# A change to a kernel

A Trainium2 kernel in Tile. Each change is traced through the code before it is run; then its result is given, and at the end why.

## The inputs

From the reference program:

~~~python
D_MODEL = 1024
BATCH = 1
SEQ = 256
DEPTH = 1
GRID_W = 64
CTX_LEN = 256
HG_DIM = 128
HG_WIDTH = D_MODEL // 2
HG_HEADS = HG_WIDTH // HG_DIM
MLP_WIDTH = D_MODEL - HG_WIDTH
MLP_HEADS = 4
MLP_DIM = MLP_WIDTH // MLP_HEADS
MLP_CHUNK = 128
SCAN_CHUNK = 32
MIX_WIDTH = HG_WIDTH + MLP_WIDTH
PROJ_WIDTH = 5 * HG_WIDTH + 2 * MLP_WIDTH
D_FF = 2816
CONV_W = 3
EPS = 1e-6
PLE_DIM = 256
BRANCH_WIDTH = D_MODEL // 2
N_BRANCH = 3
FOX_HEAD_DIM = 64
FOX_HEADS = BRANCH_WIDTH // FOX_HEAD_DIM
FOX_WIDTH = FOX_HEADS * FOX_HEAD_DIM
FOX_BLOCK = 128
SC_WIDTH = BRANCH_WIDTH
SC_KERNEL = 3
DN_HEAD_DIM = 128
DN_HEADS = BRANCH_WIDTH // DN_HEAD_DIM
DN_WIDTH = DN_HEADS * DN_HEAD_DIM
DN_CONV = 4
DN_CHUNK = 64
D_FF_2 = 128 * ((8 * D_MODEL // 3 + 127) // 128)
FFN_CONV = 3
IN_SIZES = (3 * FOX_WIDTH, FOX_HEADS, 3 * SC_WIDTH, 3 * DN_WIDTH, DN_HEADS, DN_HEADS, DN_WIDTH, N_BRANCH * D_MODEL)
IN_WIDTH = sum(IN_SIZES)
_drawn_inputs = setup_inputs
def setup_inputs(seed=0):
    out = dict(first_inputs(seed))
    for name, value in second_inputs(seed + 1).items():
        if name != "x":
            out[name + "_2"] = value
    return out
def setup_inputs(seed=0):
    import zlib
    import numpy as np
    out = dict(_drawn_inputs(seed))
    spreads = {}
    factors = {'ctx': 8.0,
     'c_ctx': 8.0,
     'hg_norm': 2.909,
     'sgu_norm_g': 2.85,
     'sgu_norm_b': 8.0,
     'b_spatial': 2.812,
     'conv_b': 8.0,
     'g_mix_2': 2.927,
     'fox_q_gain_2': 132.15,
     'fox_k_gain_2': 200.0,
     'dn_norm_gain_2': 34.179,
     'g_ffn_2': 14.934,
     'g_ple_2': 200.0,
     'w_ple_gate_2': 24.336,
     'p_2': 8.0,
     'b_fox_f_2': 6.396,
     'w_ple_2': 8.0}
    for name, (base, spread) in spreads.items():
        noise = np.random.default_rng([zlib.crc32(name.encode()), seed]).standard_normal(out[name].shape)
        drawn = base * np.exp(spread * noise) if base else spread * noise
        out[name] = __import__('jax').numpy.asarray(drawn.astype(out[name].dtype))
    for name, factor in factors.items():
        out[name] = (out[name] * factor).astype(out[name].dtype)
    return out
~~~

## The kernel

This version passes the check below. Parts that the changes do not touch are left out, as marked.

~~~python
from itertools import chain
import numpy as np
import concourse.bass as bass
from concourse import mybir
F32 = mybir.dt.float32
F32R = mybir.dt.float32r
I32 = mybir.dt.int32
AF = mybir.ActivationFunctionType
ALU = mybir.AluOpType
AX = mybir.AxisListType
PSUM = bass.MemoryType.PSUM
EPS = 1e-6
# ... lines 13 to 19 left out
VEC = {}
# ... lines 21 to 36 left out
    at = lambda name, n=128, i=0: t[:, CST[name] + i : CST[name] + i + n]
# ... lines 38 to 58 left out
def interleave(main, fill, ratio=1.0):
    owed = 0.0
    alive = True
    for _ in main:
        owed += ratio
        while alive and owed >= 1.0:
            owed -= 1.0
            alive = next(fill, StopIteration) is not StopIteration
    for _ in fill:
        pass
class Net:
# ... lines 70 to 74 left out
    def plan_weights(self):
# ... lines 76 to 81 left out
        for j, n in enumerate(self.ada_after):
# ... lines 83 to 86 left out
            for _ in range(n):
                i = next(ada)
# ... lines 89 to 119 left out
        self.raw, self.split = {}, {}
# ... lines 121 to 125 left out
    def _load(self):
        key, ap, _ = self.plan[self.loaded]
        n = ap.shape[1]
        t = self.place.pop(key)() if key in self.place else self.wraw.tile([128, n], F32, tag="raw", name="raw")
        self.nc.sync.dma_start(t[:], ap)
        self.raw[key] = t
# ... lines 132 to 134 left out
    def _split(self):
# ... lines 136 to 139 left out
        if sp:
# ... lines 141 to 147 left out
            for at in range(0, n, 1024):
                c = slice(at, min(n, at + 1024))
                more = self.extra is not None and key[0] in self.extra[0] and key[1] % 2
                whi, wlo = self.extra[1:] if more else (self.whi, self.wlo)
# ... lines 152 to 175 left out
        mm = self.nc.tensor.matmul
        mm(ps, wh, xh, start=start, stop=False)
        mm(ps, wl, xh, start=False, stop=False)
        mm(ps, wh, xl, start=False, stop=stop)
# ... lines 180 to 188 left out
    def product(self, ps, parts, b0, K, xh, xl, tok=slice(0, 256)):
# ... lines 190 to 192 left out
    def panel(self, key, xh, xl, look=1):
        parts = self.weights(key, look)
        ps = self.pm.tile([128, 2, 256], F32, tag="mm", name="ps")
# ... lines 196 to 203 left out
    def two_wide(self, keys, xh, xl, n, mid):
        parts = [self.weights(key, 2 - i) for i, key in enumerate(keys)]
        ps = [[self.pm.tile([128, n], F32, tag="mm", name="psw") for _ in range(2)] for _ in keys]
# ... lines 207 to 218 left out
    def two_panels(self, keys, xh, xl, mid=None):
        parts = [self.weights(key, 2 - i) for i, key in enumerate(keys)]
        ps = [self.pm.tile([128, 2, 256], F32, tag="mm", name="ps") for _ in keys]
# ... lines 222 to 234 left out
    def panels(self, name, n, xh, xl):
        first = self.two_panels([(name, 0), (name, 1)], xh, xl)
        for j in range(n):
            yield j, first[j] if j < 2 else self.panel((name, j), xh, xl)
    def tokens(self, parts, xh, xl, b):
        ps = self.pm.tile([128, 256], F32, tag="mm", name="psv")
# ... lines 241 to 261 left out
    def token_sums(self, acc):
        st = self.pc.tile([128, 2], F32, tag="ch", name="st")
# ... lines 264 to 268 left out
    def rstd(self, acc, n):
        r = self.small.tile([128, 2], F32, tag="rstd", name="r")
        self.rsqrt(r[:], self.token_sums(acc)[:], n)
        return r
    def factor(self, acc, func=None):
        r = self.rstd(acc, 1024)
        if func is not None:
            self.table(func, r[:, 0:1])
        return self.keep(self.spread(r))
    def keep(self, ps):
        t = self.small.tile([128, 256], F32, tag="bcs", name="bcs", bufs=1)
        self.nc.scalar.copy(t[:], ps[:])
        return t
    def spread(self, cols):
        nc = self.nc
        dg = self.small.tile([128, 256], F32, tag="diag", name="dg", bufs=1)
        for b in range(2):
            nc.vector.tensor_scalar(dg[:, b * 128 : b * 128 + 128], self.eye, cols[:, b : b + 1], None, ALU.mult)
        ps = self.pc.tile([128, 256], F32, tag="ch", name="bc")
        nc.tensor.matmul(ps[:], self.ones, dg[:], start=True, stop=True)
        return ps
    def square_add(self, acc, x, first, gain=1.0, pool=None):
        nc = self.nc
        if first:
# ... lines 293 to 297 left out
    def hilo(self, hi, lo, x, by=None):
        self.nc.scalar.copy(hi, x)
        (by or self.nc.vector).tensor_tensor(lo, x, hi.bitcast(F32), ALU.subtract)
    def norm_split(self, x, bc, gain, hh, hl, shift=None, ks=range(8)):
        nc = self.nc
        for k in ks:
            h = self.small.tile([128, 256], F32, tag="h", name="h")
            nc.vector.scalar_tensor_tensor(h[:], x[:, k], gain[:, k : k + 1], bc[:], ALU.mult, ALU.mult)
            if shift is None:
                self.hilo(hh[:, k], hl[:, k], h[:])
            else:
                sh = shift[:, k : k + 1]
                nc.scalar.activation(hh[:, k], h[:], AF.Identity, bias=sh)
                nc.vector.scalar_tensor_tensor(hl[:, k], h[:], sh, hh[:, k].bitcast(F32), ALU.add, ALU.subtract)
    def build(self):
        tc, nc, A = self.tc, self.nc, self.A
        from contextlib import ExitStack
        with ExitStack() as es:
# ... lines 316 to 320 left out
            self.hp = pool("h", 1)
            self.extra = None
            self.pm, self.pc = pool("pm", 4, space=PSUM), pool("pc", 4, space=PSUM)
            self.plan_weights()
            x = self.res.tile([128, 8, 256], F32, tag="x", name="x")
            nc.sync.dma_start(x[:].rearrange("p k t -> p (k t)"), A["xT"])
            vec = self.cpool.tile([128, NV], F32, name="vec")
            first = VEC["norm_ffn"]
            nc.sync.dma_start(vec[:, 0:first], A["vec"][:, 0:first])
            self.V = lambda name, n, at=0: vec[:, VEC[name] + at : VEC[name] + at + n]
            cst = self.cpool.tile([128, NC], F32, name="cst")
            nc.sync.dma_start(cst[:, 0:272], A["cst"][:, 0:272])
            self.also["in1", 3] = [(vec[:, first:NV], A["vec"][:, first:NV]), (cst[:, 272:NC], A["cst"][:, 272:NC])]
            C = lambda name, n=128: cst[:, CST[name] : CST[name] + n]
            self.eye, self.ones, self.low, self.triu = C("eye"), C("ones"), C("low"), C("triu")
            self.ones_low = C("ones", 256)
            self.lev = lambda n: C("lev6") if n == 6 else cst[:, CST["lev"] + 64 * n : CST["lev"] + 64 * n + 64]
            self.eye_c = cst[:, CST["lev"] + 384 : CST["lev"] + 448]
            self.ind = cst[:, CST["ind"] : CST["ind"] + 64]
            self.fold = cst[:, CST["fold"] : CST["fold"] + 16]
            self.eps = self.cpool.tile([128, 1], F32, name="eps")
            nc.vector.memset(self.eps[:], EPS)
            self.rows = self.cpool.tile([128, NR], F32, name="rows")
            self.also["in1", 6] = [(self.rows[:], A["rows"])]
            self.mod = self.cpool.tile([128, 48], F32, name="mod")
            x1 = self.mixer1(x)
            x2 = self.ffn1(x1)
            x3 = self.mixer2(x2)
            with tc.tile_pool(name="ple", bufs=1) as P, tc.tile_pool(name="plew", bufs=2) as W2:
                p = P.tile([128, 2, 256], F32, name="p")
                nc.scalar.dma_start(p[:].rearrange("p k t -> p (k t)"), A["pT"])
                ph = P.tile([128, 2, 256], F32R, name="ph")
                pl = P.tile([128, 2, 256], F32R, name="pl")
                self.hilo(ph[:], pl[:], p[:])
                x4 = self.ffn2(x3)
                self.ple(x4, P, W2, ph, pl)
    def mixer1(self, x):
        tc, nc, A, V = self.tc, self.nc, self.A, self.V
        ctxp = tc.tile_pool(name="mix1", bufs=1)
        P = ctxp.__enter__()
        work = tc.tile_pool(name="mix1w", bufs=2)
        W2 = work.__enter__()
        ctx = []
        def ctx_tile():
            ctx.append(P.tile([128, 8, 256], F32, tag="ctx", name="ctx"))
            return ctx[0][:].rearrange("p k t -> p (k t)")
        self.also["in1", 2] = [(ctx_tile, A["ctxT"])]
        sgu = P.tile([128, 1024], F32, name="sgu")
        wsp = P.tile([128, 4, 128], F32, name="wsp")
        bsp = P.tile([1, 512], F32, name="bsp")
        bs = P.tile([33, 512], F32R, name="bs")
        nc.gpsimd.memset(bs[:].bitcast(F32), 0.0)
        one = P.tile([33, 128], F32R, name="one")
        nc.gpsimd.memset(one[:].bitcast(F32), 1.0)
        self.also["in1", 5] = [(sgu[:], A["sgu"]), (wsp[:].rearrange("p h q -> p (h q)"), A["w_sp"]), (bsp[:], A["b_sp"])]
        self.home["in1", 1] = [[(P, "gv"), (P, "ug")], [(P, "S"), (P, "f1")]]
        for k, tag in enumerate(("K", "Kc", "vt", "ctx")):
            self.place["ada", k] = lambda tag=tag: P.tile([128, 2048], F32, tag=tag, name="ada0")
        cs = P.tile([128, 8, 32], F32, name="cs")
        nc.vector.memset(cs[:], 0.0)
        self.table(AF.Silu, self.eps[:])
        def squares(t):
            acc = [self.small.tile([128, 256], F32, tag="acc", name="acc") for _ in range(2)]
            for k in range(8):
                self.square_add(acc[k % 2][:], t[:, k], k < 2, 1.0, W2)
            return acc
        def ada0(t):
            w = self.weights(("ada", t), t < 7) if t else w0
            ps = self.pc.tile([128, 256], F32, tag="ch", name="psa")
            for k in range(8):
                j = 32 * (k % 4)
                nc.tensor.matmul(ps[j : j + 32], cs[:, k], w[:, 256 * k : 256 * k + 256], start=k < 4, stop=k >= 4, tile_position=(0, j))
            r = W2.tile([128, 256], F32, tag="w", name="adar", bufs=5)
            nc.scalar.copy(r[:], ps[:])
            yield
            pt = self.pc.tile([128, 2, 2], F32, tag="ch", name="pta")
            for m in range(2):
                nc.tensor.matmul(pt[:, m], r[:, 128 * m : 128 * m + 128], self.fold[:, 0:2], start=True, stop=True)
            nc.vector.tensor_tensor(view(modc[:, 0, t : t + 1], [[16, 2], [8, 2]]), view(pt[:, 0, 0:1], [[1, 2], [2, 2]]),
                                    view(V("b_ada", 1, t), [[0, 2], [8, 2]]), ALU.add)
            a = view(A1[:, 0, t : t + 1], [[8, 2]])
            nc.vector.scalar_tensor_tensor(a, view(modc[:, 0, 8 + t : 9 + t], [[16, 2]]), 1.0, bcol(V("norm_mix", 1, t), 2), ALU.add, ALU.mult)
        def ada(g):
            ps = self.pm.tile([128, 512], F32, tag="mm", name="psa")
            for k in range(8):
                w = self.weights(("ada", 8 * g + k))
                for j in range(4):
                    nc.tensor.matmul(ps[32 * j : 32 * j + 32], cs[:, k], w[:, 512 * j : 512 * j + 512],
                                     start=k == 0, stop=k == 7, tile_position=(0, 32 * j))
                if k < 7:
                    yield
            r = W2.tile([128, 512], F32, tag="w", name="adar", bufs=5)
            nc.scalar.copy(r[:], ps[:])
            pt = self.pc.tile([128, 4, 4], F32, tag="ch", name="pta")
            for m in range(4):
                nc.tensor.matmul(pt[:, m], r[:, 128 * m : 128 * m + 128], view(self.eye, [[32, 4]]), start=True, stop=True)
            nc.vector.tensor_tensor(self.mod[:, 16 * g : 16 * g + 16].rearrange("p (j m) -> p m j", j=4), pt[:],
                                    V("b_ada", 16, 16 * g).rearrange("p (j m) -> p m j", j=4), ALU.add)
            yield
        modc = P.tile([128, 2, 16], F32, name="modc")
        A1 = P.tile([128, 2, 8], F32, name="A1")
        hh, hl = self.pair(0)
        hc, lc = self.pair(1)
        def gates(j):
            g, d = divmod(j - 2, 2)
            f = fs[g]
            parts = self.weights(("in1", j))
            tiles = [self.pm.tile([128, 512], F32, tag="mm", name="psf") for _ in range(2)]
            for c, h, l in ((slice(0, 256), hh, hl), (slice(256, 512), hc, lc)):
                for m in range(2):
                    self.product(tiles[m][:, c], parts, 8 * m, 8, h, l)
                yield
            for m, ps in enumerate(tiles):
                at = (2 * g + m) * 256
                c = slice(at, at + 256)
                nc.scalar.activation(f[:, d, m * 256 : m * 256 + 256], ps[:, 0:256], AF.Sigmoid)
                nc.scalar.activation(K[:, d, c], ps[:, 0:256], AF.Sigmoid, scale=-1.0)
                fc = W2.tile([128, 256], F32, tag="fc", name="fc")
                nc.scalar.activation(fc[:], ps[:, 256:512], AF.Sigmoid)
                nc.scalar.activation(Kc[:, d, c], ps[:, 256:512], AF.Sigmoid, scale=-1.0)
                if d == 0:
                    rev = view(fc[:, 255:256], [[-1, 256]])
                    nc.vector.tensor_tensor_scan(rev, rev, rev, 1.0, ALU.mult, ALU.min)
                    nc.vector.tensor_tensor(Kc[:, d, at : at + 255], Kc[:, d, at : at + 255], fc[:, 1:256], ALU.mult)
                else:
                    nc.vector.tensor_tensor_scan(fc[:], fc[:], fc[:], 1.0, ALU.mult, ALU.min)
                    nc.vector.tensor_tensor(Kc[:, d, at + 1 : at + 256], Kc[:, d, at + 1 : at + 256], fc[:, 0:255], ALU.mult)
        def queries(g, ps):
            sg = W2.tile([128, 2, 256], F32, tag="w", name="sg", bufs=5)
            nc.scalar.activation(sg[:], ps[:], AF.Sigmoid)
            q = qt[:, g * 512 : g * 512 + 512]
            nc.vector.scalar_tensor_tensor(q, ps[:].rearrange("p a b -> p (a b)"), HD,
                                           sg[:].rearrange("p a b -> p (a b)"), ALU.mult, ALU.mult)
        def values(j, dst, blocks, func):
            parts = self.weights(("in1", j))
            half = (j % 2) * 256
            for b in range(blocks):
                ps = self.tokens(parts, hh, hl, b) if b < 2 else self.tokens(parts, hc, lc, b - 2)
                nc.scalar.activation(dst[:, b, half : half + 256], ps[:], func)
        def gla(g):
            at = g * 512
            f = fs[g]
            q = qt[:, at : at + 512]
            sg = S[:, 4 * g : 4 * g + 4]
            mul = lambda o, a, b: nc.vector.tensor_tensor(o, a, b, ALU.mult)
            ksum = W2.tile([128, 512], F32, tag="w", name="ksum", bufs=5)
            nc.vector.tensor_tensor(ksum[:], K[:, 0, at : at + 512], K[:, 1, at : at + 512], ALU.add)
            ps = self.pc.tile([128, 4, 128], F32, tag="ch", name="pss")
            for i in range(4):
                c = slice(i * 128, i * 128 + 128)
                nc.tensor.matmul(ps[:, i], ksum[:, c], q[:, c], start=True, stop=True)
            mul(sg, ps[:], view(self.eye, [[0, 4], [1, 128]]))
            mul(Q[:, 0, at : at + 512], q, f[:, 1])
            mul(Q[:, 1, at : at + 512], q, f[:, 0])
            yield
            tot = [f[:, 0], f[:, 1]]
            for n in range(8):
                B = 1 << n
                nb = 512 // (2 * B)
                kx = W2.tile([128, 512], F32, tag="w", name="kx", bufs=5)
                nc.scalar.copy(view(kx[:, 0:1], [[2 * B, nb], [B, 2], [1, B]]),
                               view(K[:, 0, at : at + 1], [[2 * B, nb], [1024 + B, 2], [1, B]]))
                ps = self.pc.tile([128, 4, 128], F32, tag="ch", name="pss")
                for i in range(4):
                    if n < 7:
                        qa = view(Q[:, 0, at + 128 * i : at + 128 * i + 1], [[2 * B, 64 // B], [1024 + B, 2], [1, B]])
                    elif i % 2 == 0:
# ... lines 488 to 515 left out
        def outputs(g):
            st = self.pc.tile([128, 2, 2], F32, tag="ch", name="ost")
            for h in (2 * g, 2 * g + 1):
                at = h * 256
                sc = W2.tile([128, 2, 256], F32, tag="w", name="sc", bufs=5)
                ps = self.pc.tile([128, 2, 256], F32, tag="ch", name="psc")
# ... lines 522 to 527 left out
                po = self.pc.tile([128, 256], F32, tag="ch", name="po")
# ... lines 529 to 541 left out
        def heads(g):
# ... lines 543 to 545 left out
            for i in range(2):
# ... lines 547 to 549 left out
                bc = self.spread(r[:, 2 * i : 2 * i + 2])
# ... lines 551 to 563 left out
        def spatial():
            self.hilo(bs[0:1], bs[32:33], bsp[:])
            for b in range(2):
# ... lines 567 to 582 left out
                ps = self.pc.tile([128, 4, 128], F32, tag="ch", name="psz")
# ... lines 584 to 591 left out
        def more(j):
            for _ in range(self.ada_after[j]):
                next(later)
        def fill():
            for j in (8, 9):
                values(j, gv, 2, AF.Gelu)
                more(j)
                yield
            for j in (10, 11):
                ugates(j)
                more(j)
                yield
            sp = spatial()
            for j in (12, 13):
                for _ in range(2):
                    next(sp, None)
                zgates(j)
                yield
        def fill0():
            for j in (4, 5):
                for _ in gates(j):
                    pass
                more(j)
                yield
            for j in (6, 7):
                values(j, vt, 4, AF.Copy)
                more(j)
                yield
        def main1():
            o = outputs(0)
            for i, _ in enumerate(gla(1)):
                if i % 4 == 1:
                    next(o, None)
                yield
            yield from o
            yield from outputs(1)
        EN = mybir.EngineType
        mods = [ada0(t) for t in range(8)]
        pq = [self.pm.tile([128, 2, 256], F32, tag="mm", name="ps") for _ in range(2)]
        def row_block(k, j):
            for m in range(2):
                wh, wl = self.block(parts[j], 8 * m + k)
                self.mm3(pq[j][:, m], wh, wl, hh[:, k], hl[:, k], k == 0 and m == 0, k == 7 and m == 1)
        with tc.manual_schedule(engines={EN.PE, EN.Activation, EN.DVE}):
            warm = W2.tile([128, 256], F32, tag="w", name="warm", bufs=5)
            nc.vector.memset(warm[:], 0.0)
            def busy(n):
                ps = self.pc.tile([128, 256], F32, tag="ch", name="psw")
                for _ in range(n):
                    nc.tensor.matmul(ps[:], warm[:, 0:128], warm[:], start=True, stop=True)
            busy(8)
            acc = squares(x)
            nc.scalar.activation(cs[:, :, 0], V("c", 8), AF.Silu)
            nc.scalar.activation(cs[:, :, 1], V("c_ctx", 8), AF.Silu)
            r = self.rstd(acc, 1024)
            self.put_off = []
            w0 = self.weights(("ada", 0), 3)
            (h0, l0), (h1, l1), (h2, l2), (h3, l3) = self.put_off
            self.put_off = None
            parts = [self.weights(("in1", j), 2 - j) for j in range(2)]
            h0()
            next(mods[0])
            bcx = self.keep(self.spread(r))
            l0()
            next(mods[0], None)
            busy(4)
            h1()
            self.norm_split(x, bcx, A1[:, 0], hh, hl, modc[:, 0, 0:8], [0])
            l1()
            row_block(0, 0)
            next(mods[1])
            h2()
            l2()
            h3()
            l3()
            row_block(0, 1)
        with tc.manual_schedule(engines={EN.PE}):
            steps = [[("m", 1), ("m", 2), ("m", 2), ("m", 3), ("x", 1)]]
            for n in range(4, 8):
                steps.append([("m", n - 1), ("m", n), ("x", n - 2)])
            steps.append([("m", 7), ("x", 6), ("x", 7)])
            for kind, k in chain(*steps):
                if kind == "m":
                    next(mods[k], None)
                else:
                    self.norm_split(x, bcx, A1[:, 0], hh, hl, modc[:, 0, 0:8], [k])
                    for j in range(2):
                        row_block(k, j)
        self.dump("modc", modc[:])
        fs = [P.tile([128, 2, 512], F32, tag=f"f{g}", name="f") for g in range(2)]
        K = P.tile([128, 2, 1024], F32, tag="K", name="K")
        Kc = P.tile([128, 2, 1024], F32, tag="Kc", name="Kc")
        Q = P.tile([128, 2, 1024], F32, tag="ctx", name="Q")
        qt = P.tile([128, 1024], F32, tag="qt", name="qt")
        vt = P.tile([128, 4, 512], F32, tag="vt", name="vt")
        gv = P.tile([128, 2, 512], F32, tag="gv", name="gv")
        ug = P.tile([128, 4, 256], F32, tag="ug", name="ug")
        S = P.tile([128, 8, 128], F32, tag="S", name="S")
        Sx, oT = [], []
        for g in range(2):
            so = P.tile([128, 8, 128], F32, tag=f"f{g}", name="so")
            Sx.append(so[:, 0:4])
            oT.append(so[:, 4:8].rearrange("p (h b) t -> p h (b t)", h=2))
# ... lines 695 to 709 stand in the diff
            heads(g)
        self.dump("mod", self.mod[:, 16:48])
        x1 = self.res.tile([128, 8, 256], F32, tag="x", name="x1")
        acc = self.small.tile([128, 256], F32, tag="acc", name="acc", bufs=2)
        A2 = self.small.tile([128, 8], F32, tag="A2", name="A2", bufs=1)
        nc.vector.scalar_tensor_tensor(A2[:], self.mod[:, 32:40], 1.0, V("norm_ffn", 8), ALU.add, ALU.mult)
        g = self.pair(0, 258)
        sh = view(self.mod[:, 24:25], [[1, 8], [0, 2]])
        nc.scalar.copy(g[0][:, :, 256:258], sh)
        nc.vector.tensor_tensor(g[1][:, :, 256:258], sh, g[0][:, :, 256:258].bitcast(F32), ALU.subtract)
        for j, ps in self.panels("out1", 4, mh, ml):
            for m in range(2):
                i = 2 * j + m
                nc.vector.scalar_tensor_tensor(x1[:, i], ps[:, m], self.mod[:, 16 + i : 17 + i], x[:, i], ALU.mult, ALU.add)
                self.square_add(acc[:], x1[:, i], i == 0)
                self.pre(g, i, x1[:, i], A2[:, i : i + 1])
            if j == 0:
                self.table(AF.Sqrt, x1[:, 0, 0:1])
        self.acc, self.g, self.A2 = acc, g, A2
        self.dump("x1", x1[:])
        work.__exit__(None, None, None)
        ctxp.__exit__(None, None, None)
        return x1
    def head_norm(self, o, s, hh, hl):
        nc = self.nc
        st = self.pc.tile([4, 256], F32, tag="ch", name="hst")
        for h in range(4):
            sq = self.small.tile([128, 256], F32, tag="sq", name="sq")
            nc.scalar.activation(sq[:], o[h], AF.Square)
            nc.tensor.matmul(st[:], self.ind[:, 15 - h : 19 - h], sq[:], start=h == 0, stop=h == 3)
        r = self.small.tile([4, 256], F32, tag="hrs", name="hrs", bufs=1)
        nc.scalar.activation(r[:], st[:], AF.Sqrt, bias=self.eps[0:4], scale=1.0 / 128)
        nc.vector.reciprocal(r[:], r[:])
        self.hilo(self.rr[0:4], self.rr[32:36], r[:])
        yield
        for h in range(4):
            nc.vector.tensor_tensor(o[h], o[h], s[:, h], ALU.mult)
        for h in range(4):
            bc = self.pc.tile([128, 256], F32, tag="ch", name="hbc")
            nc.tensor.matmul(bc[:], bcol(self.pick[:, h : h + 1], 128), self.rr[:], start=True, stop=True)
            t = self.small.tile([128, 256], F32, tag="h", name="h")
            nc.vector.tensor_tensor(t[:], o[h], bc[:], ALU.mult)
            self.hilo(hh[:, h], hl[:, h], t[:])
    def ffn1(self, x1):
        tc, nc, V = self.tc, self.nc, self.V
        x2 = self.res.tile([128, 8, 256], F32, tag="x", name="x2")
        with (tc.tile_pool(name="ffn1", bufs=1) as P, tc.tile_pool(name="ffn1w", bufs=2) as W2,
              tc.tile_pool(name="ffn1h", bufs=4) as xhi, tc.tile_pool(name="ffn1l", bufs=4) as xlo):
            self.extra = ("up1",), xhi, xlo
            ah = P.tile([128, 22, 256], F32R, name="ah")
            al = P.tile([128, 22, 256], F32R, name="al")
            def gated(j, a, g, ba=None):
                g = g.rearrange("p (r c) -> p r c", r=4)
                acc = W2.tile([128, 4, 64], F32, tag="cacc", name="cacc")
                w = lambda i: V("conv_w", 1, 9 * j + i)
                nc.scalar.activation(acc[:], g, AF.Identity, bias=V("conv_b", 1, j), scale=w(4))
                for dy in (-1, 0, 1):
                    for dx in (-1, 0, 1):
                        if dx == 0 and dy == 0:
                            continue
                        r0, r1 = max(0, -dy), min(4, 4 - dy)
                        c0, c1 = max(0, -dx), min(64, 64 - dx)
                        o = acc[:, r0:r1, c0:c1]
                        nc.vector.scalar_tensor_tensor(o, g[:, r0 + dy : r1 + dy, c0 + dx : c1 + dx],
                                                       w((dy + 1) * 3 + dx + 1), o, ALU.mult, ALU.add)
                nc.scalar.activation(acc[:], acc[:], AF.Gelu)
                t = W2.tile([128, 256], F32, tag="prod", name="prod")
                u = acc[:].rearrange("p r c -> p (r c)")
                if ba is None:
                    nc.vector.tensor_tensor(t[:], a, u, ALU.mult)
                else:
                    nc.vector.scalar_tensor_tensor(t[:], a, ba, u, ALU.add, ALU.mult)
                self.hilo(ah[:, j], al[:, j], t[:], nc.gpsimd)
            hh, hl = self.pair(1)
            bcs = []
            def norm():
                bcs.append(self.factor(self.acc, AF.Gelu))
                self.norm_split(x1, bcs[0], self.A2, hh, hl, self.mod[:, 24:32])
            ps = self.two_wide([("up1", 0), ("up1", 1)], *self.g, 258, norm)
            bc = bcs[0]
# ... lines 790 to 802 left out
            acc = [self.small.tile([128, 256], F32, tag="acc", name="acc", bufs=2) for _ in range(2)]
# ... lines 804 to 815 left out
    def between(self, x2):
        nc, V = self.nc, self.V
        r, r2, v1, v2, t = (self.small.tile([128, 2], F32, tag=t, name=t) for t in ("rstd", "rstd2", "rv", "rv2", "rt"))
# ... lines 819 to 823 left out
        both = self.keep(self.spread(r2))
        xb = self.res.tile([128, 8, 256], F32, tag="x", name="xb")
        def finish():
            t = self.small.tile([128, 2], F32, tag="rt", name="rt")
            self.rsqrt_of(r[:], v1, t)
            bc = self.spread(r)
# ... lines 830 to 833 left out
    def down(self, key, ah, al):
        parts = None
        for m in range(8):
            ps = self.pm.tile([128, 256], F32, tag="mm", name="psd")
# ... lines 838 to 844 left out
    def mixer2(self, x2):
# ... lines 846 to 853 left out
        first = next(qk_panels)
        x, both, finish = self.between(x2)
        hh, hl = self.pair(1)
        self.norm_split(x2, both, self.gain, hh, hl)
# ... lines 858 to 870 left out
        st = self.pc.tile([16, 256], F32, tag="ch", name="fst")
        for j, ps in chain([first], qk_panels):
# ... lines 873 to 880 left out
        ps = self.pm.tile([32, 256], F32, tag="mm", name="pss")
# ... lines 882 to 886 left out
        pt = self.pm.tile([128, 2, 16], F32, tag="mm", name="pst")
# ... lines 888 to 921 left out
        pf = self.pc.tile([8, 256], F32, tag="ch", name="pf")
# ... lines 923 to 937 left out
        for i in range(8):
            b = self.pc.tile([128, 256], F32, tag="ch", name="fbc")
# ... lines 940 to 954 left out
        dst_ = self.pc.tile([8, 256], F32, tag="ch", name="dst")
# ... lines 956 to 973 left out
        for i in range(8):
            b = self.pc.tile([128, 256], F32, tag="ch", name="dbc")
# ... lines 976 to 981 left out
        def fox():
# ... lines 983 to 985 left out
            def scores(h):
# ... lines 987 to 991 left out
                ps = self.pc.tile([128, 384], F32, tag="ch", name="fps")
# ... lines 993 to 1009 left out
            def turn(h):
                pr = soft.pop(h)
                pT = self.pc.tile([128, 384], F32, tag="ch", name="pT")
# ... lines 1013 to 1017 left out
            def outs(h):
                pq = turned.pop(h)
                rw = slice(64 * (h % 2), 64 * (h % 2) + 64)
                if h % 2 == 0:
                    done["py"] = self.pc.tile([128, 256], F32, tag="ch", name="py")
# ... lines 1023 to 1046 left out
        mm = nc.tensor.matmul
        def delta_scores(h):
# ... lines 1049 to 1052 left out
            ps = self.pc.tile([128, 384], F32, tag="ch", name="dps")
# ... lines 1054 to 1061 left out
            pk = self.pc.tile([128, 384], F32, tag="ch", name="pk")
# ... lines 1063 to 1070 left out
            pq = self.pc.tile([128, 384], F32, tag="ch", name="pq")
# ... lines 1072 to 1074 left out
            pv = self.pc.tile([128, 2, 128], F32, tag="ch", name="pv")
# ... lines 1076 to 1078 left out
        def delta_inverse(g, Yf, XTc):
# ... lines 1080 to 1083 left out
            bank = lambda name: self.pc.tile([128, 4, 64], F32, tag="ch", name=name)
# ... lines 1085 to 1124 left out
        def delta_out(U, od):
            ps = lambda: self.pc.tile([128, 4, 128], F32, tag="ch", name="pu")
# ... lines 1127 to 1140 left out
            for h in range(4):
                po = self.pc.tile([128, 256], F32, tag="ch", name="dpo")
# ... lines 1143 to 1145 left out
        def delta():
# ... lines 1147 to 1154 left out
            while gs:
                for g in list(gs):
                    if next(g, StopIteration) is StopIteration:
# ... lines 1158 to 1169 left out
        def branch(t):
# ... lines 1171 to 1174 left out
            gates = []
            if t == 2:
                gates = done["gates"]
            for half in range(2):
                if t < 2:
                    gates = []
                    for j in range(2):
                        yield from gate(20 + 4 * t + 2 * half + j, gates)
                parts = self.weights(("br2", 2 * t + half))
                for pr in range(2):
                    ps = self.pm.tile([128, 2, 256], F32, tag="mm", name="psb")
# ... lines 1186 to 1188 left out
                    g = gates[pr if t < 2 else 2 * half + pr]
# ... lines 1190 to 1205 left out
        def fill():
# ... lines 1207 to 1233 left out
            done["gates"] = []
            for j in range(28, 32):
                yield from gate(j, done["gates"])
        def main():
            d, f = delta(), fox()
            while True:
                a = next(d, StopIteration)
                b = next(f, StopIteration)
# ... lines 1242 to 1246 left out
        for _ in branch(2):
            pass
# ... lines 1249 to 1253 left out
        for j, ps in self.panels("o2", 4, gh, gl):
# ... lines 1255 to 1266 left out
    def ffn2(self, x3):
        tc, nc, V = self.tc, self.nc, self.V
        x4 = self.res.tile([128, 8, 256], F32, tag="x", name="x4")
        with (tc.tile_pool(name="ffn2", bufs=1) as P, tc.tile_pool(name="ffn2w", bufs=2) as W2):
# ... lines 1271 to 1286 left out
            def norm():
                bcs.append(self.factor(self.acc, AF.Silu))
                self.norm_split(x3, bcs[0], V("g_ffn", 8), hh, hl)
# ... lines 1290 to 1309 left out
    def ple(self, x4, P, W2, ph, pl):
# ... lines 1311 to 1313 left out
        for j in range(4):
            ps = self.pm.tile([128, 2, 256], F32, tag="mm", name="psp")
# ... lines 1316 to 1319 left out
        for j, ps in self.panels("pg", 4, *self.g):
# ... lines 1321 to 1327 left out
def arrays_of(i):
# ... lines 1329 to 1366 left out
    at = [0]
# ... lines 1368 to 1370 left out
    gates = col(7).reshape(1024, 3, 1024)[:, [1, 0, 2]].reshape(1024, 3072)
    w_in2 = np.concatenate([col(0), col(3), col(2), col(6), gates], axis=1)
    w_in2s = np.concatenate([col(1), col(5), col(4)], axis=1)
    br = np.concatenate([panels(i["w_branch_2"][0, n], 512) for n in (1, 0, 2)])
    a = {
        "vec": np.concatenate([vec[k] for k in VEC], axis=1), "cst": constants(),
        "rows": np.concatenate([row(v) for v in rows], axis=1), "sgu": np.concatenate([row(v) for v in sgu], axis=1),
        "xT": act(i["x"][0]), "ctxT": act(i["ctx"][0]), "pT": act(i["p_2"][0, 0]),
# ... lines 1379 to 1398 left out
~~~

## The check

Each version is built for the chip and then run in the instruction-level simulator with its race detector on. The run must end, and the outputs must be finite and agree with the reference within bounds. A version can fail by a data race, a semaphore race, a deadlock, NaN or inf, wrong values, a read of memory that it has not written, or a refusal by the build. The simulator fills memory that was never written with NaN and refuses most reads of bytes that still belong to an earlier tile. Tile gives a tile its slot at its first write; tiles of one tag take their slots in the order in which the code first writes them, while other ready work may be reordered; a deadlock over slots is found when the kernel is built. The race detector takes semaphore waits and drains, with what follows from them, as order. Queue order serves between TensorE's matmuls and transposes, except in the row-tile case below; on another engine it does not order a compute instruction's write after an earlier compute instruction's read, whatever the distance. It also counts as data races, when nothing orders them, two engines on one PSUM bank and 32-partition quadrant, reads included; two matmuls from different row tiles of one tiling mode into one bank and quadrant; and two Pool instructions in which different Q7 cores both read or both write the same 16 partitions, the cores being counted from each operand's start partition. A wait on an engine's compute instruction covers its earlier compute instructions. Most reads of SBUF or PSUM bytes last written under another tensor's name are refused, padding included.

## Change 1, to the kernel above

~~~diff
--- before.py
+++ after.py
@@ -695,15 +695,18 @@
         sz = P.tile([128, 4, 256], F32, tag="qt", name="sz")
         for g in range(2):
             queries(g, pq[g])
-        self.norm_split(ctx[0], self.keep(self.spread(self.rstd(squares(ctx[0]), 1024))), A1[:, 1], hc, lc, modc[:, 1, 0:8])
         later = chain(ada(1), ada(2))
-        first = [gates(2), gates(3)]
-        for g in first:
-            next(g)
-        for j in (2, 3):
-            for _ in first[j - 2]:
-                pass
-            more(j)
+        with tc.manual_schedule(engines={EN.PE}):
+            first = [gates(2), gates(3)]
+            next(first[0])
+            r = self.rstd(squares(ctx[0]), 1024)
+            next(first[1])
+            self.norm_split(ctx[0], self.keep(self.spread(r)), A1[:, 1], hc, lc, modc[:, 1, 0:8])
+            for g in first:
+                next(later)
+                next(later)
+                for _ in g:
+                    pass
         interleave(gla(0), fill0(), 0.6)
         interleave(main1(), fill(), 0.4)
         for g in range(2):
~~~

### Trace

1. The diff has one hunk, after `queries(g, pq[g])`.
 - Removed: the one-line `self.norm_split(ctx[0], ...)` ahead of the gates. It touches tags "acc", "w" or its like, "rstd", "diag", "bcs", "h", and one "ch" bank each for `st` and `bc`.
 - Kept in place: `later = chain(ada(1), ada(2))`.
 - Added: `with tc.manual_schedule(engines={EN.PE})` around everything up to the end of both gates.
 - Changed order: first half of gates(2), `squares`/`rstd` of the context, first half of gates(3), `norm_split` into `hc`, `lc`.
 - Changed fill: `more(2)` after gates(2) and `more(3)` after gates(3) become two `next(later)` before each second half. This touches PSUM tag "mm" and the weight plan.

2. Who writes the moved operands? `gates(j)` runs its first trip with `(slice(0, 256), hh, hl)`. `hh` and `hl` were filled for k = 0 to 7 by the earlier `norm_split(x, ...)` calls. In `gates(j)`, `hc` and `lc` are read only in the second trip, `(slice(256, 512), hc, lc)`, and the new `norm_split(ctx[0], ...)` stands before any second trip in the code. No unwritten read arises there.

3. Is `ctx[0]` present? `ctx_tile` appends when the DMA tied to `self.also["in1", 2]` is placed. The earlier version used `ctx[0]` before `weights(("in1", 2))`. Now it is used after `next(first[0])`, which calls those weights. The use is therefore later than before, and `Q`, the next tile of tag "ctx", is written only in `gla(0)`, after the block. The context lifetime closes.

4. `A1[:, 1]` and `modc[:, 1, 0:8]` are written in `ada0(t)` for t = 0 to 7. `steps` ends with `("m", 7)` twice in all, once in n = 7 and once in the tail, so `mods[7]` has been run through. The scale and shift for the context exist before the new place of `norm_split`.

5. The "ch" banks: `self.pc` has 4. `token_sums` takes one for `st`, read by `rsqrt`. `spread` takes one for `bc`, read by the copy in `keep`. The consumers are on ScalarE or VectorE and depend on no later TensorE work. PE reaches the `token_sums` matmuls after the first half of gates(2), and those need only the squares of the context. Nothing circular is printed there.

6. The "mm" banks: `self.pm` is `pool("pm", 4, space=PSUM)`. A `[128, 2, 256]` F32 tile is 2 x 256 x 4 = 2048 bytes per partition, one bank. A `[128, 512]` F32 tile is also 2048 bytes, one bank. All carry tag "mm", so 4 slots serve them all. By code order of first writes:
 - `pq[0]`, `pq[1]`: slots 0 and 1, live from `row_block` until `queries(0, ...)` and `queries(1, ...)` have read them.
 - gates(2): `tiles = [... for _ in range(2)]`, both written in the first trip, m = 0 and m = 1: slots 2 and 3.
 - gates(3): two more, both written in its first trip. They need slots 0 and 1, which `queries` releases through ScalarE's Sigmoid and VectorE's `scalar_tensor_tensor`. Neither of those needs later PE work, so these first writes proceed.

 After `next(first[1])` all four slots hold gate tiles, and each has only columns 0:256 written.

7. What comes next on PE? The first trip of `for g in first:` runs `next(later)`. That starts `ada(1)`: `ps = self.pm.tile([128, 512], F32, tag="mm", name="psa")`, then k = 0 fetches `self.weights(("ada", 8))` and issues four matmuls into `ps[32 * j : 32 * j + 32]` for j = 0 to 3. These are the first writes of a fifth "mm" tile. The second `next(later)` issues k = 1 into it. Only after these does `for _ in g` resume gates(2) with `hc`, `lc`.

8. Can a slot be free for the fifth tile at that point? The oldest holder is `tiles[0]` of gates(2). Its release needs all of its accessors. Two of them are the products on `tiles[0][:, 256:512]` in the second trip, and after these come the four activations that read `ps[:, 0:256]` and `ps[:, 256:512]`. The ScalarE readers are traced only after both trips: `for m, ps in enumerate(tiles)` follows the `for c, h, l` loop. Gates(3) has the same shape, and its second trip is later still. So every one of the four slots waits on a PE instruction that the code places behind the ada matmul.

9. Could the scheduler move the second half of gates(2) ahead? Outside a manual block ready work may be reordered, and the second trip makes no first write of a tag, so the first-write order would not stop it. The new block names PE in `tc.manual_schedule(engines={EN.PE})`, and the earlier code uses the same form to hold a hand-written interleave of PE work. The queue order of PE is then the traced order: ada(1) k = 0, ada(1) k = 1, gates(2) second half. The Trainium skill's TensorE page states that matmuls start and complete in program order and that only weight loads are pulled ahead, so the engine does not escape either.

10. The cycle, written out: the ada(1) k = 0 matmul waits for an "mm" slot; the slot waits for the release of a gate tile; the release waits for the gates' second trip on PE; that trip stands behind the ada(1) matmul. No semaphore value or timing changes this. It does not depend on how fast `queries` finishes, since those slots are already spent on gates(3).

11. Did the earlier order avoid it? There gates(2) was run to its end, giving back two banks once its activations were done, before any `more(j)` could start `ada(1)`. At most 4 were live at that first write plus a waiting tile whose predecessors were all earlier in the code. The new order takes away exactly that property.

12. Remaining places. `self.ada_after` decides how many ada keys stand after the `in1` keys of gates(2) and gates(3) in the plan. Its values and the body of `weights` are left out, so whether 2 and 2 match the plan is not decided here. `r` of tag "rstd" is read by `spread` soon after, with no other "rstd" tile between. The first trips of gates use disjoint columns of each bank from the second; the start flags inside `product` are left out but that function is unchanged, and each call sequence into a given bank keeps its order. The K and Kc writes stay after the `ada0` tiles of those tags.

13. Weighing: the slot cycle of steps 6 to 10 is on every schedule, because five "mm" tiles are demanded of four banks with the PE order fixed. It would be met while the kernel is built, before any simulated access. The unseen weight plan could only add a second fault. The forecast is a deadlock over the PSUM slots of tag "mm".

Verdict before the run: it deadlocks (chance of passing: 4 in 100).

### Result

The version deadlocked.

~~~text
DeadlockException: Deadlock detected!
Tile raw_299 (needed by I-300, InstDMACopy from kernel.py::130) is waiting for a slot of tag 'raw' (without tag= or offset=, a tile's tag is its name) of pool 'wraw' (bufs=3); all of that tag's slots are held by raw_206, raw_250, raw_281.
Tile psa_708 (needed by I-709, InstMatmult from kernel.py::408) is waiting for a slot of tag 'mm' of pool 'pm' (bufs=4); all of that tag's slots are held by psf_533, psf_534, psf_619, psf_620.
If the tiles on a line above must be live at the same time, raise bufs= for their tag or give some of them another tag.
  line 1398, in kernel: with _tile.TileContext(nc) as tc:
~~~

## Trying a fix

Steps 6 to 10 found it: `psa_708` of I-709, the first `ada(1)` matmul, wants a fifth "mm" slot while `psf_533`, `psf_534` (gates(2)) and `psf_619`, `psf_620` (gates(3)) await second trips behind it on PE. The `raw_299` line, for I-300, is likely a companion wait. The repair must finish gates(2) before `ada(1)` starts.

~~~diff
--- before.py
+++ after.py
@@ -703,9 +703,8 @@
             next(first[1])
             self.norm_split(ctx[0], self.keep(self.spread(r)), A1[:, 1], hc, lc, modc[:, 1, 0:8])
-            for g in first:
-                next(later)
-                next(later)
+            for j, g in zip((2, 3), first):
                 for _ in g:
                     pass
+                more(j)
         interleave(gla(0), fill0(), 0.6)
         interleave(main1(), fill(), 0.4)
~~~

Gates(2) now ends before `ada(1)` first writes: its activations return two of four banks, so at most gates(3)'s two and one ada bank stay live. `more(j)` restores the counts and the weight-call order of the passing kernel. The manual block and the split context work stay. The risk left is the `raw` wait, should it be a separate fault under fixed PE order; the unchanged weight order makes that unlikely. Chance of passing: 86 in 100.

The patched version passed the check.

The pass bears out that finishing gates(2) first removes the slot cycle. The `raw_299` wait is gone too, but the patch also replaces two `next(later)` per gate by `more(j)`, whose counts are left out, so the pass does not settle whether that wait only followed from the "mm" cycle. The patched version was not run on a chip. It cures the fault and gives up the `ada(1)` matmuls ahead of the second half of gates(2); whatever steps `more(2)` takes still stand ahead of the second half of gates(3). "The repair must finish gates(2) before `ada(1)` starts" is too strict: taking `psa` from `self.pc`, tag "ch", would also avoid the "mm" slots, though it would hold one of the four "ch" banks through all steps of `ada(1)`.

## Why change 1 failed

By the stated slot rules, a tile takes its slot at its first write and holds it until its last use, so the slots of a tag must not all wait on work that a fixed queue order places behind the next first write. In the passing kernel the first halves also filled the four banks, but gates(2) ran to its end before `more(2)`, and no manual order bound this part.

On a chip. The build stops while the instructions are being ordered, so no program exists and nothing reaches a chip.

The trace in hindsight. The forecast was right, by the real cause. Steps 6 to 8 decided it, with step 9 adding the fixed TensorE order. Step 8 is false in one count: "Two of them are the products on `tiles[0][:, 256:512]`". The second trip calls `self.product` once per tile, for m = 0 and m = 1, so `tiles[0]` gets one call; the cycle stands. Step 9 rested on a reading of `manual_schedule`, whose body is not printed, and the result bears it out. Step 12 left open whether two `next(later)` per gate fit the left-out `ada_after`. The patched version goes back to `more(j)`, so its pass does not settle that. The trace did not foresee the "raw" wait, which is gone in the patched version though no line of that pool was touched.

To carry over. When a change starts a new accumulation between two halves of open ones under a manual TensorE order, count the tiles of its PSUM tag that are first written but not yet released at that point. If they fill `bufs` and each release needs a later TensorE instruction, the build deadlocks.
